# A change to a kernel

A Trainium2 kernel in raw Bass. Each change is traced through the code before it is run; then its result is given, and at the end why.

## The inputs

From the reference program:

~~~python
D_MODEL = 2048
BATCH = 1
SEQ = 256
DEPTH = 1
DEC_BATCH = 8
DEC_SEQ = 1
PAST_LEN = 1024
PAGE_SIZE = 128
N_HEADS = 8
HEAD_DIM = 64
V_DIM = 2 * HEAD_DIM
ATTN_QK = N_HEADS * 2 * HEAD_DIM
ATTN_WIDTH = N_HEADS * V_DIM
D_CONV = 1024
CONV_WIDTH = 3
D_FF = 5632
ROPE_THETA = 500000.0
ROT_DIM = HEAD_DIM // 4
Q_BLOCK = 128
LN_EPS = 1e-5
NEG_INF = -1e30
DEEPNORM_ALPHA = (2.0 * DEPTH) ** 0.25
DEEPNORM_BETA = (8.0 * DEPTH) ** -0.25
SPLIT_SIZES = (ATTN_QK, ATTN_QK, ATTN_WIDTH, D_CONV, D_CONV, D_CONV, D_MODEL, D_MODEL)
SPLIT_OFFSETS = [int(o) for o in np.cumsum(SPLIT_SIZES)[:-1]]
D_IN = int(sum(SPLIT_SIZES))
kernel_name = 'hybrid_diffattn_shortconv_macaron_deepnorm_step'
_drawn_inputs = setup_inputs
def setup_inputs(seed: int = 0) -> dict:
    key = jax.random.key(seed)
    ks = jax.random.split(key, 24)
    n_pages = PAST_LEN // PAGE_SIZE
    n_used = DEC_BATCH * n_pages
    n_pool = n_used + (n_used + 3) // 4
    def nrm(k, shape, scale):
        return jax.random.normal(k, shape, jnp.float32) * scale
    return {
        'x_prompt': nrm(ks[0], (BATCH, SEQ, D_MODEL), 1.0),
        'x_sample': nrm(ks[1], (DEC_BATCH, DEC_SEQ, D_MODEL), 1.0),
        'cache_k': nrm(ks[2], (DEPTH, n_pool, PAGE_SIZE, N_HEADS, V_DIM), 1.0),
        'cache_v': nrm(ks[3], (DEPTH, n_pool, PAGE_SIZE, N_HEADS, V_DIM), 1.0),
        'state_conv': nrm(ks[4], (DEPTH, DEC_BATCH, CONV_WIDTH - 1, D_CONV), 1.0),
        'page_table': jax.random.permutation(ks[5], n_pool)[:n_used].reshape(DEC_BATCH, n_pages).astype(jnp.int32),
        'ln_g': 1.0 + nrm(ks[6], (DEPTH, 3, D_MODEL), 0.02),
        'ln_b': nrm(ks[7], (DEPTH, 3, D_MODEL), 0.02),
        'ffn1_w_gate': nrm(ks[8], (DEPTH, D_MODEL, D_FF), D_MODEL ** -0.5),
        'ffn1_w_up': nrm(ks[9], (DEPTH, D_MODEL, D_FF), D_MODEL ** -0.5),
        'ffn1_w_down': nrm(ks[10], (DEPTH, D_FF, D_MODEL), D_FF ** -0.5 * DEEPNORM_BETA),
        'w_in': nrm(ks[11], (DEPTH, D_MODEL, D_IN), D_MODEL ** -0.5),
        'conv_w': nrm(ks[12], (DEPTH, CONV_WIDTH, D_CONV), CONV_WIDTH ** -0.5),
        'lambda_q1': nrm(ks[13], (DEPTH, HEAD_DIM), 0.1),
        'lambda_k1': nrm(ks[14], (DEPTH, HEAD_DIM), 0.1),
        'lambda_q2': nrm(ks[15], (DEPTH, HEAD_DIM), 0.1),
        'lambda_k2': nrm(ks[16], (DEPTH, HEAD_DIM), 0.1),
        'subln_g': 1.0 + nrm(ks[17], (DEPTH, V_DIM), 0.02),
        'w_attn_out': nrm(ks[18], (DEPTH, ATTN_WIDTH, D_MODEL), ATTN_WIDTH ** -0.5 * DEEPNORM_BETA),
        'w_conv_out': nrm(ks[19], (DEPTH, D_CONV, D_MODEL), D_CONV ** -0.5 * DEEPNORM_BETA),
        'w_o': nrm(ks[20], (DEPTH, D_MODEL, D_MODEL), D_MODEL ** -0.5 * DEEPNORM_BETA),
        'ffn2_w_gate': nrm(ks[21], (DEPTH, D_MODEL, D_FF), D_MODEL ** -0.5),
        'ffn2_w_up': nrm(ks[22], (DEPTH, D_MODEL, D_FF), D_MODEL ** -0.5),
        'ffn2_w_down': nrm(ks[23], (DEPTH, D_FF, D_MODEL), D_FF ** -0.5 * DEEPNORM_BETA),
    }
def setup_inputs(seed=0):
    import zlib
    import numpy as np
    out = dict(_drawn_inputs(seed))
    spreads = {}
    factors = {'lambda_q1': 7.841, 'lambda_k1': 8.0, 'lambda_q2': 7.725, 'lambda_k2': 8.0, 'subln_g': 8.0}
    for name, (base, spread) in spreads.items():
        noise = np.random.default_rng([zlib.crc32(name.encode()), seed]).standard_normal(out[name].shape)
        drawn = base * np.exp(spread * noise) if base else spread * noise
        out[name] = __import__('jax').numpy.asarray(drawn.astype(out[name].dtype))
    for name, factor in factors.items():
        out[name] = (out[name] * factor).astype(out[name].dtype)
    return out
~~~

## The kernel

This version passes the check below. Parts that the changes do not touch are left out, as marked.

~~~python
import itertools
from contextlib import ExitStack, contextmanager
import numpy as np
import concourse.bass as bass
from concourse import mybir
ALU = mybir.AluOpType
ACT = mybir.ActivationFunctionType
F32 = mybir.dt.float32
F32R = mybir.dt.float32r
I32 = mybir.dt.int32
AX = mybir.AxisListType.X
P = 128
D = 2048
T = 256
B = 8
N = T + B
F = 5632
HEADS, HD, VD = 8, 64, 128
DC = 1024
PAGE, PAGES = 128, 8
DT, FT, AT = D // P, F // P, DC // P
KC, MC = 2, 4
RING = 4
LEAD = 3
WARM = 8
WC = MC * P
ALPHA = 2.0 ** 0.25
# ... lines 28 to 40 stand in the diff
NEG = -1e30
ROT = 8
SLOTS = PAGES + 1
PT = 2
PAGE_SLOTS = 9
SEQS = 4
GROUPS = B // SEQS
HEAD_STATS = 22
LATE = DT - MC
# ... lines 50 to 56 left out
    def add(self, by=1):
# ... lines 58 to 84 left out
def program(nc, a, out):
    with ExitStack() as ctx:
# ... lines 87 to 98 left out
        TILE = N * 4
# ... lines 100 to 117 left out
        y_norm = shifted("y_norm", [P, DT, N], F32, x_at + DT * TILE)
# ... lines 119 to 122 left out
        ident = at("ident", [P, P])
        ones = at("ones", [P, P])
# ... lines 125 to 135 left out
        shift = at("shift", [P, N])
        mean_at = top
        mean = at("mean", [P, N])
        mean_sq = at("mean_sq", [P, N])
        rstd = at("rstd", [P, N])
# ... lines 141 to 151 left out
        EVEN, ODD, EARLY = RAW + 6, LATE // 2 * (RAW + 6) + 40, 3328
        NEXT, LOW, PAIR = RAW + 62, 640, 1296
# ... lines 154 to 158 left out
        def raw_tile(t, lo, cols):
            if t < LATE:
                first = 2 * PAIR + EARLY * lo + ODD * (t % 2) + EVEN * (t // 2)
            else:
                pair, k = divmod(t - LATE, KC)
                first = PAIR * pair + LOW * lo + NEXT * k
            return raw[:, first:first + cols]
        def early_columns(lo):
            first = 2 * PAIR + EARLY * lo
# ... lines 168 to 239 left out
        ps = ctx.enter_context(nc.psum_tensor("ps", [P, 8, 512], F32))
# ... lines 241 to 262 left out
        dve_step = sem("dve_step")
# ... lines 264 to 272 left out
        ln_mean = sem("ln_mean")
        ln_mean_sq = sem("ln_mean_sq")
        ln_inverse = sem("ln_inverse")
        ln_spread = sem("ln_spread")
        ln_centred = sem("ln_centred")
        pe_centred = sem("pe_centred")
        ln_spread_copied = sem("ln_spread_copied")
# ... lines 280 to 283 left out
        y_from_act = sem("y_from_act")
        y_from_dve = sem("y_from_dve")
        y_from_pool = sem("y_from_pool")
        ln_mean_copied = sem("ln_mean_copied")
# ... lines 288 to 355 left out
        y_stored = sem("y_stored")
# ... lines 357 to 381 left out
        SOFTMAX = [K_MULT[PAGES_K // 2 - 1] + 2, K_MULT[-1] + 2]
# ... lines 383 to 407 left out
        def _(sp):
            n = Count()
            def chunk(w, k0, col):
                sp.wait_ge(w_lo_ready, n.add())
                s = (n.n - 1) % RING
                src = w[k0 * P:(k0 + KC) * P, bass.ds(col, WC)].rearrange("(k p) n -> p k n", p=P)
                sp.dma_start(w_raw[:, s], src).then_inc(w_landed[s], 16)
            def x_pair(i):
                two = slice(KC * i, KC * (i + 1))
                sp.dma_start(y_norm[:, two], a["x_t"][:, two]).then_inc(x_in[i], 16)
# ... lines 418 to 445 left out
            def page_numbers(order, first, count):
                return nc.values_load_multi_w_load_instructions(
                    page_ids[0:1, order, first:first + count], engines=[mybir.EngineType.SP],
                    min_val=0, max_val=a["cache_k"].shape[1] - 1)[1]
            def page(cache, number, i):
                slot = i % PAGE_SLOTS
                sp.dma_start(kv_ring[:, slot], cache[0, bass.ds(number, 1)].rearrange("a k h e -> (a k) (h e)")
                             ).then_inc(kv_landed[slot], 16)
            numbers = {}
            def pages(x):
                for i, (_, kind, n_) in enumerate(PAGE_ORDER):
                    if PAGE_LOAD[i] != x:
                        continue
                    if i == 0:
                        sp.wait_ge(page_ids_in, 32)
                        sp.wait_ge(ln_mean, 1)
# ... lines 462 to 464 left out
                    if i >= PAGE_SLOTS:
                        _, was, m = PAGE_ORDER[i - PAGE_SLOTS]
                        if was == "k":
                            sp.wait_ge(k_free, m + 1)
                        else:
                            sp.wait_ge(v_free, m // SEQS + 1)
# ... lines 471 to 474 left out
                    chunk(a["w_in"][0], KC * c, p * WC)
                    pages((p - 2) * K_CH + c)
            x = 0
            for _, _, w, col, chunks in PANELS:
                for c in range(chunks):
                    chunk(a[w][0], KC * c, col)
                    pages(x)
                    x += 1
# ... lines 483 to 499 stand in the diff
        def _(pool):
            nc.gpsimd.memset(ones[:], 1.0).then_inc(made, 1)
            nc.gpsimd.memset(ident[:], 0.0).then_inc(made, 1)
            nc.gpsimd.memset(eps[:, 0:1], LN_EPS / ALPHA ** 2).then_inc(made, 1)
            nc.gpsimd.memset(eps[:, 1:2], LN_EPS).then_inc(made, 1)
            nc.gpsimd.memset(pick[:], 0.0).then_inc(made, 1)
            pool.wait_ge(made, 5)
            nc.gpsimd.affine_select(out=ident[:], in_=ident[:], compare_op=ALU.not_equal, fill=1.0, base=0,
                                    pattern=[[-1, P]], channel_multiplier=1).then_inc(made, 1)
            for g in range(GROUPS):
                for part in range(2):
                    if part == 1:
                        pool.wait_ge(made, 7 + 2 * g)
                    nc.gpsimd.affine_select(out=pick[:, g], in_=pick[:, g], compare_op=ALU.not_equal, fill=1.0,
                                            base=-(2 * g + part) * HEADS, pattern=[[-1, HEADS], [-P // SEQS, SEQS]],
# ... lines 515 to 523 left out
            def query(b):
                pool.dma_start(q_bcast[:, b % SEQS], q_scratch[b:b + 1].broadcast_to([P, DC])
                               ).then_inc(qb_landed[b % SEQS], 16)
            def gather_rotated(z):
                for half, c in itertools.product(range(2), range(2)):
                    first = c * HD + half * ROT
                    pool.dma_start(rot[c * HD:(c + 1) * HD, half], z[first:first + ROT, :, 0:T]).then_inc(rot_in, 16)
            def put_back(k, z):
                pool.wait_ge(roped, k)
                for half, c in itertools.product(range(2), range(2)):
                    first = c * HD + half * ROT
                    pool.dma_start(z[first:first + ROT, :, 0:T], rot[c * HD:(c + 1) * HD, half]).then_inc(rot_back, 16)
# ... lines 536 to 554 left out
            pool.wait_ge(ln_mean_copied, 1)
            for i in POOL_CENTRES:
                two = y[:, KC * i:KC * (i + 1)]
                nc.gpsimd.tensor_tensor(two, two, mean[:].rearrange("p (a n) -> p a n", a=1).broadcast_to([P, KC, N]),
                                        ALU.add).then_inc(ln_centred, 1)
            for t in POOL_SHIFTS:
                pool.wait_ge(ln_scaled, (NORMS - 1) * DT + KC * (t // KC + 1))
                nc.gpsimd.tensor_scalar(y_norm[:, t], y_norm[:, t], ln_g[:, NORMS - 1, t:t + 1], ln_b[:, NORMS - 1, t:t + 1],
                                        ALU.mult, ALU.add).then_inc(y_from_pool, 1)
        @block.tensor
        def _(pe):
# ... lines 566 to 579 left out
            def panel_chunk(banks, hi, lo, c, chunks, ready=None, first_bank=None, last_bank=None, by_tile=True):
                pe.wait_ge(w_lo_ready, n.add() + RING)
                s = (n.n - 1) % RING
                if c == 0 and ready is not None:
                    for k in range(KC):
                        pe.wait_ge(*ready(k))
                        for m in range(MC):
                            if k == 0:
                                bank_free(banks, m, first_bank, last_bank)
                            mm = products(banks, s, m, k, hi, lo, k, False)
                    mm.then_inc(w_used, 1)
# ... lines 591 to 593 left out
                if c < chunks - 1 or not by_tile:
                    for k, m in itertools.product(range(KC), range(MC)):
# ... lines 596 to 598 left out
                        mm = products(banks, s, m, k, hi, lo, c * KC + k, last)
                        if last and m < MC - 1:
                            mm.then_inc(tile_done, 1)
                    mm.then_inc(w_used, 1)
                    return
                for m in range(MC):
                    for k in range(KC):
                        kt = c * KC + k
                        mm = products(banks, s, m, k, hi, lo, kt, kt == chunks * KC - 1)
                    mm.then_inc(w_used if m == MC - 1 else tile_done, 1)
# ... lines 609 to 615 left out
            def side_by_side(hi, lo, chunks, ready):
# ... lines 617 to 629 left out
                for k in range(KC):
                    for s in range(1 - k, 2):
# ... lines 632 to 636 left out
                        for m in range(MC):
                            if k == 0:
                                bank_free(s, m, None, None)
                            mm = products(s, s, m, k, hi, lo, k, False)
                        if k == KC - 1:
                            mm.then_inc(w_used, 1)
# ... lines 643 to 645 left out
            def panel_by_tile(banks, hi, lo, chunks):
# ... lines 647 to 652 left out
                for m in range(MC):
                    for c, s in zip((chunks - 2, chunks - 1), slots):
                        for k in range(KC):
                            kt = c * KC + k
                            mm = products(banks, s, m, k, hi, lo, kt, kt == chunks * KC - 1)
                        if m == MC - 1:
                            mm.then_inc(w_used, 1)
                        elif c == chunks - 1:
                            mm.then_inc(tile_done, 1)
# ... lines 662 to 670 left out
            def first_panels(k):
                for banks, c in itertools.product(range(2), range(K_CH)):
# ... lines 673 to 677 left out
                    for m in range(MC):
# ... lines 679 to 681 left out
                        for kk in range(KC):
# ... lines 683 to 687 left out
                            mm = nc.tensor.matmul(acc, wl, hi, start=False, stop=(kt == DT - 1))
                        if m == MC - 1:
                            mm.then_inc(w_used, 1)
                        elif c == K_CH - 1:
                            mm.then_inc(tile_done, 1)
# ... lines 693 to 710 left out
            def all_features(bank, x, start, stop):
                return nc.tensor.matmul(ps[:, bank, 0:N], ones[:], x, start=start, stop=stop)
            def by_block(bank, x, start, stop):
                for j in range(BLOCKS):
                    mm = nc.tensor.matmul(ps[QUARTER * j:QUARTER * (j + 1), bank, 0:BLOCK], ones[:, 0:QUARTER],
                                          x[:, BLOCK * j:BLOCK * (j + 1)], start=start, stop=stop, skip_group_check=True)
                return mm
            def out_and_norm(k, hi, lo, chunks, ready=None):
# ... lines 719 to 732 left out
                by_block(2, y_norm[:, DT - 2], True, False)
                all_features(0, one_sum[:], True, False)
                pe.wait_ge(out_of[1], uses[1](MC))
                by_block(1, y[:, DT - 1], False, True).then_inc(ln_sums, 1)
                pe.wait_ge(ln_partial, 2 * k)
                by_block(2, sq_sum[:], False, False)
                pe.wait_ge(ln_squared, 7 * k)
                by_block(2, y_norm[:, DT - 1], False, True).then_inc(ln_sums, 1)
                all_features(0, y[:, DT - 1], False, True).then_inc(ln_mean, 1)
# ... lines 742 to 752 stand in the diff
                        row = slice(QUARTER * j, QUARTER * j + 1)
# ... lines 754 to 768 stand in the diff
                                             z[:, t, j * P:(j + 1) * P], ident[:])
                mm.then_inc(turned, 1)
            def to_rows():
                nc.tensor.transpose(ps[0:ROWS, 4, 0:P], s_cols[:], ident[:]).then_inc(turned, 1)
            pe.sem_inc(w_used, RING)
            for banks in range(2):
                pe.sem_inc(out_of[banks], MC)
            pe.wait_ge(made, 1)
            for _ in range(WARM):
                nc.tensor.matmul(ps[:, 2 * MC - 1, 0:P], ones[:], ones[:], start=True, stop=True)
            ffn(1, 0, 1)
            first_panels(1)
            def prompt_scores(h):
# ... lines 782 to 786 left out
                if h > NORMED[0][-1]:
                    pe.wait_ge(o_turned, sum(h > heads[-1] for heads in NORMED))
                    pe.wait_ge(o_new_ready, sum(x + new < HEAD[h] for x, new in zip(SOFTMAX, NEW_TOKEN)))
                for c in range(2):
                    q, k = z_q[c * HD:(c + 1) * HD, h], z_k[c * HD:(c + 1) * HD, h]
                    nc.tensor.matmul(ps[:, 4 + c, 0:P], q[:, 0:P], k[:, 0:P], start=True, stop=True)
                    mm = nc.tensor.matmul(ps[:, 4 + c, P:3 * P], q[:, P:T], k[:, 0:T], start=True, stop=True)
                mm.then_inc(sc_done, 1)
            def turn_attention(h):
                pe.wait_ge(at_ready, h + 1)
                for b in range(3):
                    mm = nc.tensor.transpose(ps[:, 4, b * P:(b + 1) * P], attn[:, b], ident[:])
                mm.then_inc(at_turned, 1)
# ... lines 800 to 805 left out
            def turn_out(i):
                pe.wait_ge(o_normed, i + 1)
                for k in range(len(NORMED[i]) * PT):
                    mm = nc.tensor.transpose(ps[:, 4 + k // 4, (k % 4) * P:(k % 4 + 1) * P],
                                             o_tok[:, k // PT, k % PT], ident[:])
                mm.then_inc(o_kept, 1)
            def page_values(step):
# ... lines 813 to 818 left out
                for half in (1, 0) if step == 0 else (0, 1):
                    if step == 0 and half == 0:
                        pe.wait_ge(o_new_ready, 1)
                    for k in range(SEQS):
                        at_page = PAD * (1 - g) + (k * SLOTS + j) * 2 * HEADS
                        rows = slice(k * P // SEQS, (k + 1) * P // SEQS)
                        mm = nc.tensor.matmul(ps[rows, 6 + half], s_flat[:, at_page:at_page + P // SEQS],
                                              kv_ring[:, slots[k], half * WC:(half + 1) * WC],
                                              start=(j == 0), stop=(j == PAGES - 1), skip_group_check=True)
                mm.then_inc(v_free, 1)
            def middle(x):
# ... lines 830 to 834 left out
                if x == LAMBDA_SUM:
                    pe.wait_ge(lam_prod_ready, 2)
                    nc.tensor.matmul(ps[:, 7, 0:2], ones[0:HD, :], lam_prod[:], start=True, stop=True).then_inc(lam_sum, 1)
# ... lines 838 to 855 left out
                for g in range(GROUPS):
                    turn, sums = SOFTMAX_BANKS[g]
                    if x == SOFTMAX[g] - 1:
# ... lines 859 to 861 left out
                        nc.tensor.transpose(ps[0:64, turn, 0:P], s_max[:], ident[:]).then_inc(ss_turned, 1)
                    if x == SOFTMAX[g] + 1:
                        pe.wait_ge(ss_diag, g + 1)
                        nc.tensor.matmul(ps[:, turn, 0:64], ones[0:64], s_diag[:], start=True, stop=True).then_inc(ss_bcast, 1)
                    if x == SOFTMAX[g] + 7:
                        pe.wait_ge(ss_sums, g + 1)
                        nc.tensor.matmul(ps[:, sums, 0:64], ones[:], s_max[:], start=True, stop=True).then_inc(ss_den, 1)
# ... lines 869 to 881 left out
                if x == BY_HEAD:
                    pe.wait_ge(sums_ready, 1)
                    for h in range(HEADS):
                        at_col = (h % MC) * (P - 1)
                        mm = nc.tensor.transpose(ps[:, 6 + h // MC, at_col:at_col + P], s_sums[:, h * VD:(h + 1) * VD], ident[:])
                    mm.then_inc(by_head, 1)
                if x == BY_HEAD + 3:
                    pe.wait_ge(os_square, 1)
                    nc.tensor.matmul(ps[:, 7, 0:B * HEADS], ones[:], o_sqs[:], start=True, stop=True).then_inc(os_sumsq, 1)
# ... lines 891 to 903 left out
        def _(sc):
# ... lines 905 to 908 left out
            def split_hi(times):
                for _ in range(times):
# ... lines 911 to 914 left out
                    nc.scalar.activation(w_hi[:, s], w_raw[:, s], ACT.Copy).then_inc(w_hi_ready, 1)
# ... lines 916 to 938 left out
            def hi_pair(k, i):
                if k == 0:
                    two = slice(KC * i, KC * (i + 1))
                    sc.wait_ge(x_in[i], 16)
                    nc.scalar.activation(x_hi[:, two], y_norm[:, two], ACT.Copy).then_inc(x_hi_ready, 1)
                    return
                for t in range(KC * i, KC * (i + 1)):
                    sc.wait_ge(ln_scaled, (k - 1) * DT + t + 1)
# ... lines 947 to 971 left out
            def h_high(i, done):
                sc.wait_ge(*done)
                nc.scalar.activation(h_hi[:, bass.ds(i * MC, MC)], hid[:], ACT.Copy).then_inc(h_hi_ready, 1)
# ... lines 975 to 996 left out
            def square(tiles):
                nc.scalar.activation(y_norm[:, tiles], y[:, tiles], ACT.Square).then_inc(ln_squared, 1)
            def out_and_norm(k, chunks):
# ... lines 1000 to 1003 left out
                if k < NORMS:
                    nc.scalar.activation(early_columns(0), early_gb(k), ACT.Copy).then_inc(raw_hi_ready, 1)
# ... lines 1006 to 1020 left out
                for m in range(MC):
                    sc.wait_ge(out_of[1], out_n[1](m + 1 - MC))
                    square(slice(DT - MC + m, DT - MC + m + 1))
                if k < NORMS:
                    split_hi(1)
                    nc.scalar.activation(late_columns(0), late_gb(k), ACT.Copy).then_inc(raw_hi_ready, 1)
                    raw_tiles(k, range(LATE, DT))
                    split_hi(1)
                    sc.wait_ge(ln_mean, k)
                    nc.scalar.activation(mean_sq[:], mean[:], ACT.Square).then_inc(ln_mean_sq, 1)
                    split_hi(1)
                    sc.wait_ge(ln_var, k)
                    nc.scalar.activation(rstd[:], sq_sum[:], ACT.Sqrt, bias=eps[:, 0:1]).then_inc(ln_std, 1)
# ... lines 1034 to 1042 left out
                                first_panel_out(0, ACT.Silu, first_gu[:, 0])
                            split_hi(1)
                    split_hi(1)
                    return
                sc.wait_ge(ln_sums, 2 * k - 1)
                by_row = slice(0, BLOCKS * QUARTER)
                nc.scalar.activation(mean_sq[by_row, 0:BLOCK], ps[by_row, 1, 0:BLOCK], ACT.Square, scale=1.0 / D).then_inc(ln_mean_sq, 1)
                sc.wait_ge(ln_var, k)
                nc.scalar.activation(rstd[by_row, 0:BLOCK], sq_sum[by_row, 0:BLOCK], ACT.Sqrt, bias=eps[by_row, 0:1]).then_inc(ln_std, 1)
                sc.wait_ge(ln_mean, k)
                nc.scalar.activation(mean[:], ps[:, 0, 0:N], ACT.Copy, scale=-1.0 / D).then_inc(ln_mean_copied, 1)
                sc.wait_ge(ln_spread, 2)
                nc.scalar.activation(shift[:].rearrange("p (j n) -> p j n", n=BLOCK), ps[:, 1 + MC:2 * MC, 0:BLOCK], ACT.Copy
                                     ).then_inc(ln_spread_copied, 1)
                for t in ACT_SHIFTS:
# ... lines 1058 to 1067 stand in the diff
                nc.scalar.activation(dst, ps[:, bank:bank + 2].rearrange("p b n -> p (b n)"), ACT.Copy).then_inc(tok_ready, 1)
            def sample_rows(dst):
                k = tokens.n = tokens.n + 1
                sc.wait_ge(turned, k)
                nc.scalar.activation(dst, ps[0:ROWS, 4, 0:P], ACT.Copy).then_inc(tok_ready, 1)
            tokens.n = 0
            for k in range(KC):
                sc.dma_start(y_norm[:, k], a["x_t"][:, k]).then_inc(x_in_first if k == 0 else x_in[0], 16)
# ... lines 1076 to 1082 left out
            def prompt_exp(h):
                sc.wait_ge(sc_max, h + 1)
                for part in range(2):
                    for c in range(2):
                        blocks = prob[:, c, 0:1] if part == 0 else prob[:, c, 1:3]
                        i = 2 * part + c
                        nc.scalar.activation(blocks, blocks, ACT.Exp, bias=stats[:, h, 4 + i:5 + i],
                                             accum_out=stats[:, h, 8 + i:9 + i]).then_inc(sc_exp, 1)
            def attention_turned(h):
                sc.wait_ge(at_turned, h + 1)
                nc.scalar.activation(attn_t[:], ps[:, 4, 0:3 * P].rearrange("p (b q) -> p b q", b=3),
                                     ACT.Copy).then_inc(att_ready, 1)
            def prompt_out(h):
# ... lines 1096 to 1099 left out
                for part in range(2):
                    o = ps[:, 5, part * VD:(part + 1) * VD]
                    first = stats[:, h, 12 + 2 * part:13 + 2 * part]
                    nc.scalar.activation(o_tok[:, h - NORMED[i][0], part], o, ACT.Copy, scale=first)
                    nc.scalar.activation(o, o, ACT.Square, scale=first,
                                         accum_out=stats[:, h, 18 + part:19 + part]).then_inc(o_ready, 1)
# ... lines 1106 to 1124 left out
            def sample_columns(z):
                nc.scalar.activation(s_cols[:].rearrange("p (b t) -> p t b", t=AT), z[:, :, T:N], ACT.Copy).then_inc(cols_ready, 1)
# ... lines 1127 to 1129 left out
            for x in range(LEAD, MIDDLE + LEAD):
# ... lines 1131 to 1151 left out
                if x == K_TURN + LEAD + 6:
                    sc.wait_ge(s_roped, 2)
                    sc.dma_start(out["k_sample"].rearrange("b (t d) -> (b t) d", d=P), qk_s[:]).then_inc(k_sample_stored, 16)
                if x == LATE_STORES:
                    sc.wait_ge(rot_back, 2 * ROT_BACK)
                    sc.dma_start(out["k_prompt_t"].rearrange("(t p) n -> p t n", p=P), z_k[:, :, 0:T]).then_inc(k_prompt_stored, 16)
                if x == LATE_STORES + 3:
                    sc.wait_ge(tok_ready, 4)
                    sc.dma_start(out["v_prompt"].rearrange("(j p) e -> p j e", p=P), v_tok[:]).then_inc(kv_stored, 16)
                if x == V_TURN + LEAD + 1:
                    tokens(v_tok[:, 0], 4)
                    tokens(v_tok[:, 1], 6)
                    nc.scalar.activation(v_new[:], z_v[:, :, T:N], ACT.Copy).then_inc(v_new_ready, 1)
                if x == V_TURN + LEAD + 2:
                    sc.wait_ge(v_new_ready, 1)
                    sc.dma_start(out["v_sample_t"], v_new[:]).then_inc(kv_stored, 16)
# ... lines 1168 to 1173 left out
                for i, heads in enumerate(NORMED):
# ... lines 1175 to 1178 left out
                    if x == NORM[i] + LEAD + 2:
                        sc.wait_ge(o_kept, i + 1)
                        nc.scalar.activation(
                            o_all[:, heads[0]:heads[-1] + 1, 0:T],
                            ps[:, 4:6].rearrange("p b n -> p (b n)")[:, 0:len(heads) * T].rearrange("p (h n) -> p h n", n=T),
                            ACT.Copy, scale=subln[:]).then_inc(o_turned, 1)
# ... lines 1185 to 1189 left out
                if x == SOFTMAX[1] + 12:
                    sc.wait_ge(ss_attn, 2)
                    sc.wait_ge(v_free, PAGES)
                    nc.scalar.activation(s_rows, s_attn(1), ACT.Copy).then_inc(ss_kept, 1)
                if x == CONV + 4:
                    sc.wait_ge(conv_new_ready, 4)
                    nc.scalar.activation(conv_last[:], u[:, :, T - 2:T], ACT.Copy).then_inc(conv_last_ready, 1)
# ... lines 1197 to 1200 left out
                for half in range(2):
                    if x == CONV + 20 + half:
                        sc.wait_ge(conv_done, half + 1)
                        four = slice(MC * half, MC * (half + 1))
                        nc.scalar.activation(yc_hi[:, four], conv_o[:, four], ACT.Copy).then_inc(conv_hi, 1)
# ... lines 1206 to 1212 left out
                if x == BY_HEAD + 5:
                    sc.wait_ge(seqs_out, 1)
                    nc.scalar.activation(o_sqs[:].rearrange("p (h b) -> p h b", b=B), o_all[:, :, T:N], ACT.Square).then_inc(os_square, 1)
# ... lines 1216 to 1220 left out
                if t >= 0:
# ... lines 1222 to 1227 left out
                    nc.scalar.activation(o_hi[:, t:t + KC], o_all[:, t:t + KC], ACT.Copy).then_inc(o_hi_ready, 1)
# ... lines 1229 to 1240 left out
        def _(v):
# ... lines 1242 to 1246 left out
            def then(ins):
                ins.then_inc(dve_step, 1)
                v.wait_ge(dve_step, own.add())
# ... lines 1250 to 1264 left out
            def residual(t0, shifted=False):
                part = y[:, bass.ds(t0, MC)]
# ... lines 1267 to 1278 left out
            def over_tiles(x, tiles):
                return x.rearrange("p (a n) -> p a n", a=1).broadcast_to([P, tiles, N])
# ... lines 1281 to 1286 left out
            def centre(i):
                two = y[:, KC * i:KC * (i + 1)]
# ... lines 1289 to 1307 left out
            def lo_pair(k, i):
                if k == 0:
                    two = slice(KC * i, KC * (i + 1))
# ... lines 1311 to 1314 left out
                for t in range(KC * i, KC * (i + 1)):
                    v.wait_ge(ln_out, (k - 1) * DT + t + 1)
# ... lines 1317 to 1339 left out
            def norm_and_apply(k, chunks, factor):
# ... lines 1341 to 1345 left out
                sum_four(sq_sum, y_norm, 3 * MC).then_inc(ln_partial, 1)
                split_lo(2)
                v.wait_ge(ln_sums, 2 * k)
                V.tensor_scalar(mean[:], ps[:, MC, 0:N], 1.0 / D, None, ALU.mult).then_inc(ln_mean, 1)
# ... lines 1350 to 1356 left out
                v.wait_ge(ln_mean, k)
# ... lines 1358 to 1375 left out
            def first_panel_out(banks, dst):
# ... lines 1377 to 1382 left out
                V.tensor_tensor(dst, acc[:, :, 0:N], over_tiles(rstd[:], MC), ALU.mult).then_inc(out_of[banks], MC)
# ... lines 1384 to 1388 left out
            def out_and_norm(k, chunks, factor):
# ... lines 1390 to 1395 left out
                sum_four(one_sum, y, 0, first=True).then_inc(ln_first, 1)
# ... lines 1397 to 1399 left out
                V.tensor_tensor(y[:, 0:MC], y[:, 0:MC], over_tiles(shift[:], MC), ALU.subtract).then_inc(ln_shifted, 1)
# ... lines 1401 to 1412 left out
                for p in range(1, 3):
# ... lines 1414 to 1422 left out
                    then(sum_four(sq_sum, y_norm, MC * p))
# ... lines 1424 to 1431 left out
                def add_squares(m, signal=None):
                    v.wait_ge(ln_squared, 7 * k - 3 + m)
                    ins = V.tensor_tensor(sq_sum[:], sq_sum[:], y_norm[:, DT - MC + m], ALU.add)
                    if signal is None:
                        then(ins)
                    else:
                        ins.then_inc(signal, 1)
                def add_sums(m):
# ... lines 1440 to 1443 left out
                    ins = V.tensor_tensor(one_sum[:], one_sum[:], y[:, DT - MC + m], ALU.add)
                    if m < MC - 2:
                        then(ins)
                    else:
                        ins.then_inc(ln_partial, 1)
                    if m == 1:
                        add_squares(0)
                residual_panel(1, chunks, 3 * MC, factor, after=add_sums)
                v.wait_ge(ln_sums, 2 * k)
                v.wait_ge(ln_mean_sq, k)
                by_row = slice(0, BLOCKS * QUARTER)
                V.scalar_tensor_tensor(sq_sum[by_row, 0:BLOCK], ps[by_row, 2, 0:BLOCK], 1.0 / D, mean_sq[by_row, 0:BLOCK],
                                       ALU.mult, ALU.subtract).then_inc(ln_var, 1)
# ... lines 1457 to 1465 stand in the diff
                        v.wait_ge(ln_centred, POOL_CENTRES.index(i) + 1)
                    elif i in PE_CENTRES:
                        j = PE_CENTRES.index(i)
                        v.wait_ge(pe_centred, j + 1)
                        first, second = CENTRE_BANKS[j % 2]
                        v.wait_ge(ln_spread_copied, 1)
                        centred = ps[:, first:second + 1:second - first, 0:N]
                        inverse = shift[:].rearrange("p (j n) -> p j n", n=BLOCK)
                    V.tensor_tensor(y_norm[:, two].rearrange("p a (j n) -> p a j n", n=BLOCK),
                                    centred.rearrange("p a (j n) -> p a j n", n=BLOCK),
                                    inverse.rearrange("p (a j) n -> p a j n", a=1).broadcast_to([P, KC, BLOCKS, BLOCK]),
                                    ALU.mult).then_inc(ln_scaled, KC)
                v.wait_ge(ln_scaled, k * DT)
                for t in DVE_SHIFTS:
                    V.tensor_scalar(y_norm[:, t], y_norm[:, t], ln_g[:, k - 1, t:t + 1], ln_b[:, k - 1, t:t + 1],
                                    ALU.mult, ALU.add).then_inc(y_from_dve, 1)
# ... lines 1482 to 1554 left out
            def rope_prompt():
                for f in range(2):
                    ins = V.tensor_tensor(rot_t[:, f], rot[:], rot_cs[:, f].rearrange("p (a n) -> p a n", a=1)
# ... lines 1558 to 1582 left out
            def prompt_attn(h):
# ... lines 1584 to 1590 left out
                for i, b in ((0, slice(0, 1)), (1, slice(1, 3))):
                    ins = V.scalar_tensor_tensor(attn[:, b].rearrange("p b k -> p (b k)"),
# ... lines 1593 to 1596 left out
            def head_norm(i):
                heads = slice(NORMED[i][0], NORMED[i][-1] + 1)
                v.wait_ge(o_std, i + 1)
                rstd = stats[:, heads, 20:22]
# ... lines 1601 to 1621 left out
            def softmax(x, g):
                first = SOFTMAX[g]
# ... lines 1624 to 1660 left out
            def conv(x):
                taps = [conv_state[:, :, :, 0], conv_state[:, :, :, 1], u[:, :, T:N]]
                for half in range(2):
# ... lines 1664 to 1673 left out
                    for back in (1, 2):
                        if x == CONV + 5 + 4 * back + 2 * half:
                            for t in range(MC * half, MC * (half + 1)):
                                ins = V.scalar_tensor_tensor(conv_o[:, t, back:T], u[:, t, 0:T - back], conv_w[:, 2 - back, t:t + 1],
# ... lines 1678 to 1686 left out
                if x == CONV + 2:
                    V.tensor_copy(conv_new[:, :, :, 0], conv_state[:, :, :, 1]).then_inc(conv_new_ready, 1)
                    V.tensor_copy(conv_new[:, :, :, 1], u[:, :, T:N]).then_inc(conv_new_ready, 1)
                    for j in range(3):
                        ins = V.tensor_tensor(conv_t[:, j], taps[j],
# ... lines 1692 to 1707 left out
            for x in range(LEAD, MIDDLE + LEAD):
# ... lines 1709 to 1762 left out
                if x == BY_HEAD + LEAD + 1:
                    v.wait_ge(by_head, 1)
                    v.wait_ge(o_new_ready, 2)
                    for four in range(2):
                        heads = slice(MC * four, MC * (four + 1))
                        sums = ps[:, 6 + four].rearrange("p (h k g x s) -> p x s h g k", h=MC, k=SEQS, g=GROUPS, x=2)[:, 0, MC * four]
                        o = o_all[:, heads, T:N].rearrange("p h (g k) -> p h g k", k=SEQS)
                        ins = V.tensor_tensor(o, sums, o_new[:, heads].rearrange("p h (g k) -> p h g k", k=SEQS), ALU.add)
                    ins.then_inc(seqs_out, 1)
                if x == BY_HEAD + 8:
                    v.wait_ge(os_std, 1)
                    then(V.reciprocal(o_sqs[:], o_sqs[:]))
                    V.scalar_tensor_tensor(o_all[:, :, T:N], o_all[:, :, T:N], subln[:],
                                           o_sqs[:].rearrange("p (h b) -> p h b", b=B), ALU.mult, ALU.mult).then_inc(o_scaled, 1)
# ... lines 1777 to 1795 left out
                    V.tensor_tensor(m_lo[:, four], sig_conv[:, four], m_hi[:, four].bitcast(F32), ALU.subtract).then_inc(m_ready, 1)
            out_and_norm(2, K_CH, 1.0 / ALPHA)
            ffn(2, norm=3)
def rope_tables():
    inv = np.power(np.float32(500000.0), -np.arange(0, 2 * ROT, 2, dtype=np.float32) / np.float32(2 * ROT))
    ang = (np.arange(PAGE * PAGES + 1, dtype=np.float32)[:, None] * inv.astype(np.float32)).astype(np.float32)
    both = np.stack([np.cos(ang), np.sin(ang)]).astype(np.float32)
    prompt = np.broadcast_to(both[:, :T].transpose(2, 0, 1)[None, :, None], (2, ROT, HEADS, 2, T)).reshape(P, 2, T)
# ... lines 1804 to 1810 stand in the diff
    from concourse.bass_utils import run_bass_kernel_spmd
    x = {k: np.asarray(v) for k, v in inputs.items()}
    feats = lambda v, t: v.reshape(-1, t, P).transpose(2, 0, 1)
    arrays = {k: x[k] for k in _PLAIN}
    arrays |= {
        "x_t": np.concatenate([x["x_prompt"][0], x["x_sample"][:, 0]]).T.reshape(DT, P, N).transpose(1, 0, 2),
        "page_table": x["page_table"].reshape(1, -1),
        "page_table_by_step": x["page_table"].reshape(B // SEQS, SEQS, PAGES).transpose(0, 2, 1).reshape(1, -1),
        "ln_g": feats(x["ln_g"], DT), "ln_b": feats(x["ln_b"], DT), "conv_w": feats(x["conv_w"], AT),
        "state_conv": x["state_conv"][0].reshape(B, 2, AT, P).transpose(3, 2, 0, 1),
        "rope_prompt": rope_tables()[0], "rope_sample": rope_tables()[1],
        "subln_g": x["subln_g"].reshape(P, 1),
        "lambdas": np.concatenate([x["lambda_" + k] for k in ("q1", "k1", "q2", "k2")]).T,
    }
    nc = bacc.Bacc("TRN2", target_bir_lowering=False, num_devices=1)
    feed, args, outs = {}, {}, {}
    for name, v in arrays.items():
        v = np.ascontiguousarray(v)
        feed["in_" + name] = v
        args[name] = nc.dram_tensor("in_" + name, v.shape, mybir.dt.from_np(v.dtype), kind="ExternalInput").ap()
    for name, shape in _OUTS.items():
        outs[name] = nc.dram_tensor("out_" + name, shape, F32, kind="ExternalOutput").ap()
# ... lines 1833 to 1839 stand in the diff
            r["conv_prompt_t"].transpose(2, 1, 0).reshape(1, 1, 2, DC),
            r["k_sample"].reshape(1, B, 1, *heads), r["v_sample_t"].transpose(2, 1, 0).reshape(1, B, 1, *heads),
            r["conv_sample_t"].transpose(2, 3, 1, 0).reshape(1, B, 2, DC))
~~~

## The check

Each version is built for the chip and then run in the instruction-level simulator with its race detector on. The run must end, and the outputs must be finite and agree with the reference within bounds. A version can fail by a data race, a semaphore race, a deadlock, NaN or inf, wrong values, a read of memory that it has not written, or a refusal by the build. The simulator fills memory that was never written with NaN and refuses most reads of bytes that still belong to an earlier tile. The race detector takes semaphore waits and drains, with what follows from them, as order. Queue order serves between TensorE's matmuls and transposes, except in the row-tile case below; on another engine it does not order a compute instruction's write after an earlier compute instruction's read, whatever the distance. It also counts as data races, when nothing orders them, two engines on one PSUM bank and 32-partition quadrant, reads included; two matmuls from different row tiles of one tiling mode into one bank and quadrant; and two Pool instructions in which different Q7 cores both read or both write the same 16 partitions, the cores being counted from each operand's start partition. A wait on an engine's compute instruction covers its earlier compute instructions. Most reads of SBUF or PSUM bytes last written under another tensor's name are refused, padding included.

## Change 1, to the kernel above

~~~diff
--- before.py
+++ after.py
@@ -28,13 +28,14 @@
 LN_EPS = 1e-5
 NORMS = 3
 PAIRS = DT // KC
-POOL_CENTRES = (1, 3, 5, 7)
-PE_CENTRES = (2, 4, 6)
-CENTRE_BANKS = (0, 4), (6, 7)
+POOL_CENTRES = (1, 3, 4)
+PE_CENTRES = (2, 5, 7)
+DVE_CENTRES = (0, 6)
+CENTRE_BANKS = (4, 5), (6, 7)
 BLOCKS, BLOCK, QUARTER = 3, 88, 32
-ACT_SHIFTS = (0, 1, 2, 3, 4, 5, 6, 7, 10, 11, 12)
-POOL_SHIFTS = (8, 9, 13)
-DVE_SHIFTS = (14, 15)
+ACT_SHIFTS = (0, 1, 2, 3, 4, 5, 6, 8, 10, 12)
+POOL_SHIFTS = (7, 9, 11, 13, 14)
+DVE_SHIFTS = (15,)
 ROWS = B * AT
 LAMBDA_INIT = 0.8 - 0.6
 SCALE = HD ** -0.5
@@ -483,17 +484,15 @@
             out_proj(a["w_attn_out"][0], A_CH)
             out_proj(a["w_o"][0], K_CH)
             ffn(a["ffn2_w_gate"][0], a["ffn2_w_up"][0], a["ffn2_w_down"][0])
-            y_out = out["y_t"].rearrange("(t p) n -> p t n", p=P)
-            for i in range(PAIRS - 2):
-                two = slice(KC * i, KC * (i + 1))
-                if KC * i in POOL_SHIFTS:
-                    sp.wait_ge(y_from_pool, POOL_SHIFTS.index(KC * i) + KC)
-                else:
-                    sp.wait_ge(y_from_act, ACT_SHIFTS.index(KC * i) + KC)
-                sp.dma_start(y_out[:, two], y_norm[:, two]).then_inc(y_stored, 16)
-            sp.wait_ge(y_from_dve, len(DVE_SHIFTS))
-            sp.dma_start(y_out[:, DT - KC:DT], y_norm[:, DT - KC:DT]).then_inc(y_stored, 16)
-            sp.wait_ge(y_stored, 16 * PAIRS)
+            y_out = out["y_t"]
+            stores = [slice(0, 1), slice(1, KC)] + [slice(KC * i, KC * (i + 1)) for i in range(1, PAIRS - 1)]
+            for part in stores:
+                sp.wait_ge(y_from_act, sum(t < part.stop for t in ACT_SHIFTS))
+                from_pool = sum(t < part.stop for t in POOL_SHIFTS)
+                if from_pool > 0:
+                    sp.wait_ge(y_from_pool, from_pool)
+                sp.dma_start(y_out[:, part], y_norm[:, part]).then_inc(y_stored, 16)
+            sp.wait_ge(y_stored, 16 * (len(stores) + 1))
             sp.wait_ge(kv_stored, 16 * 2)
             sp.wait_ge(conv_stored, 16 * 2)
         @block.gpsimd
@@ -742,11 +741,9 @@
                 def keep(i, a):
                     nc.tensor.matmul(ps[:, CENTRE_BANKS[i % 2][a], 0:N], ident[:], y[:, KC * PE_CENTRES[i] + a],
                                      start=True, stop=False)
-                def less_mean(i):
-                    for a in range(KC):
-                        mm = nc.tensor.matmul(ps[:, CENTRE_BANKS[i % 2][a], 0:N], ident[:], mean[:], start=False, stop=True)
-                    mm.then_inc(pe_centred, 1)
-                keep(0, 1)
+                def less_mean(i, a):
+                    return nc.tensor.matmul(ps[:, CENTRE_BANKS[i % 2][a], 0:N], ident[:], mean[:], start=False, stop=True)
+                keep(0, 0)
                 pe.wait_ge(ln_inverse, 1)
                 for first in (1, 1 + MC):
                     for j in range(BLOCKS):
@@ -754,15 +751,17 @@
                         mm = nc.tensor.matmul(ps[:, first + j, 0:BLOCK], ones[row], rstd[row, 0:BLOCK], start=True, stop=True)
                     mm.then_inc(ln_spread, 1)
                 pe.wait_ge(ln_mean_copied, 1)
-                keep(0, 0)
-                less_mean(0)
+                less_mean(0, 0)
                 pe.wait_ge(ln_spread_copied, 1)
+                keep(0, 1)
+                less_mean(0, 1).then_inc(pe_centred, 1)
                 for i in range(1, len(PE_CENTRES)):
                     if i >= 2:
                         pe.wait_ge(ln_scaled, (NORMS - 1) * DT + KC * (PE_CENTRES[i - 2] + 1))
                     for a in range(KC):
                         keep(i, a)
-                    less_mean(i)
+                    less_mean(i, 0)
+                    less_mean(i, 1).then_inc(pe_centred, 1)
             def to_tokens(z, j, bank):
                 for t in range(AT):
                     mm = nc.tensor.transpose(ps[:, bank + t // 4, (t % 4) * P:(t % 4 + 1) * P],
@@ -1058,10 +1057,10 @@
                     sc.wait_ge(ln_scaled, (k - 1) * DT + KC * (t // KC + 1))
                     nc.scalar.activation(y_norm[:, t], y_norm[:, t], ACT.Identity, bias=ln_b[:, k - 1, t:t + 1],
                                          scale=ln_g[:, k - 1, t:t + 1]).then_inc(y_from_act, 1)
-                two = slice(DT - 2 * KC, DT - KC)
-                sc.wait_ge(y_from_act, len(ACT_SHIFTS))
+                two = slice(DT - KC, DT)
                 sc.wait_ge(y_from_pool, len(POOL_SHIFTS))
-                sc.dma_start(out["y_t"].rearrange("(t p) n -> p t n", p=P)[:, two], y_norm[:, two]).then_inc(y_stored, 16)
+                sc.wait_ge(y_from_dve, len(DVE_SHIFTS))
+                sc.dma_start(out["y_t"][:, two], y_norm[:, two]).then_inc(y_stored, 16)
             def tokens(dst, bank):
                 k = tokens.n = tokens.n + 1
                 sc.wait_ge(turned, k)
@@ -1457,9 +1456,14 @@
                 v.wait_ge(ln_std, k)
                 V.reciprocal(rstd[by_row, 0:BLOCK], rstd[by_row, 0:BLOCK]).then_inc(ln_inverse, 1)
                 v.wait_ge(ln_mean_copied, 1)
-                then(V.tensor_tensor(y[:, 0:KC], y[:, 0:KC], over_tiles(mean[:], KC), ALU.add))
+                def less_mean(i):
+                    two = y[:, KC * i:KC * (i + 1)]
+                    then(V.scalar_tensor_tensor(two, over_tiles(ps[:, 0, 0:N], KC), -1.0 / D, two, ALU.mult, ALU.add))
+                less_mean(DVE_CENTRES[0])
                 v.wait_ge(ln_spread, 1)
                 for i in range(PAIRS):
+                    if i == PE_CENTRES[0]:
+                        less_mean(DVE_CENTRES[1])
                     two = slice(KC * i, KC * (i + 1))
                     centred, inverse = y[:, two], ps[:, 1:1 + BLOCKS, 0:BLOCK]
                     if i in POOL_CENTRES:
@@ -1804,7 +1808,7 @@
     return prompt, np.broadcast_to(both[:, -1], (ROWS, 2, ROT))
 _PLAIN = ["cache_k", "cache_v", "ffn1_w_gate", "ffn1_w_up", "ffn1_w_down", "w_in", "w_attn_out", "w_conv_out",
           "w_o", "ffn2_w_gate", "ffn2_w_up", "ffn2_w_down"]
-_OUTS = {"y_t": (D, N), "k_prompt_t": (DC, T), "v_prompt": (T, DC), "k_sample": (B, DC), "v_sample_t": (P, AT, B),
+_OUTS = {"y_t": (P, DT, N), "k_prompt_t": (DC, T), "v_prompt": (T, DC), "k_sample": (B, DC), "v_sample_t": (P, AT, B),
          "conv_prompt_t": (P, AT, 2), "conv_sample_t": (P, AT, B, 2)}
 def kernel(**inputs):
     import concourse.bacc as bacc
@@ -1833,7 +1837,7 @@
     program(nc, args, outs)
     r = run_bass_kernel_spmd(nc, [feed], core_ids=[0]).results[0]
     r = {k: r["out_" + k] for k in _OUTS}
-    yt = r["y_t"].T
+    yt = r["y_t"].transpose(2, 1, 0).reshape(N, D)
     heads = (HEADS, VD)
     return (yt[:T].reshape(1, T, D), yt[T:].reshape(B, 1, D),
             r["k_prompt_t"].T.reshape(1, 1, T, *heads), r["v_prompt"].reshape(1, 1, T, *heads),
~~~

### Trace

1. The hunks in order.
- Constants: POOL_CENTRES (1,3,4), PE_CENTRES (2,5,7), DVE_CENTRES (0,6), CENTRE_BANKS (4,5),(6,7); the shift tiles are redistributed.
- SP stores: `y_out` unrearranged, `stores` list, waits on y_from_act and y_from_pool, final y_stored count.
- PE: `less_mean(i, a)` per bank; `keep(0, 0)` into bank 4 early; `keep(0, 1)` into bank 5 after ln_spread_copied.
- ACT store: tiles 14 and 15, waits on y_from_pool and y_from_dve.
- DVE: new `less_mean`, a scalar_tensor_tensor reading `ps[:, 0, 0:N]` for pairs 0 and 6.
- `y_t` becomes (P, DT, N); the host transpose follows.

2. Coverage. Pairs: Pool 1,3,4; PE 2,5,7; DVE 0,6. All eight appear once. Tiles: ACT 0-6, 8, 10, 12; Pool 7, 9, 11, 13, 14; DVE 15. All sixteen appear once.

3. SP stores. `stores` holds 0:1, 1:2, then 2:4 up to 12:14, eight in all. ACT counts for stops 1, 2, 4, 6, 8, 10, 12, 14 are 1, 2, 4, 6, 7, 8, 9, 10. Pool counts are 0, 0, 0, 0, 1, 2, 3, 4. For 6:8, tile 6 is ACT's seventh and tile 7 Pool's first. For 12:14, tile 12 is ACT's tenth and tile 13 Pool's fourth. Each tile is covered. y_stored receives 8 × 16 from SP and 16 from ACT, 144, and the wait is `16 * (len(stores) + 1)` = 144, met only when all have landed.

4. ACT store. Tile 14 is Pool's fifth shift, `len(POOL_SHIFTS)` = 5. Tile 15 is DVE's only one. The removed y_from_act wait guarded tile 12, which SP now stores under its own wait. On the host, [p, t, n] transposed to [n, t, p] gives feature t·128 + p, the inverse of the `x_t` layout.

5. Bank 4. `keep(0, 0)` takes over bank 4 at the place where the old `keep(0, 1)` wrote it. It reads `y[:, 4]` instead of `y[:, 5]`. PE has waited for ln_partial at 2k, raised by DVE's last add_sums, after the early residual panels, so tile 4 is final. `less_mean(0, 0)` adds `mean` after `pe.wait_ge(ln_mean_copied, 1)`. The spread matmuls between them write banks 1-3 and 5-7, so the written bits of bank 4 survive.

6. Bank 5. The second spread writes `ps[:, 5:8, 0:BLOCK]` and ACT copies it to `shift`. Could `keep(0, 1)` meet that read? `pe.wait_ge(ln_spread_copied, 1)` stands before it, which also orders it after the row-tiled spread writes. Banks 6 and 7 for i = 1 follow the same wait.

7. Reuse for i = 2. Pair 7 goes to banks 4 and 5 after `ln_scaled` ≥ 32 + 2·(2+1) = 38, DVE's multiply of pair 2, which is the reader of those banks. DVE reads `ps[:, 4:6:1]` and `ps[:, 6:8:1]` after pe_centred 1, 2, 3. PE's third group needs 38, which needs only pe_centred 1; there is no cycle.

8. Bank 0. DVE now reads it while ACT once did alone. ACT's copy increments ln_mean_copied and `v.wait_ge(ln_mean_copied, 1)` precedes both DVE reads. That wait also carries PE's `all_features(0, y[:, DT - 1], False, True).then_inc(ln_mean, 1)`, through `sc.wait_ge(ln_mean, k)`. With CENTRE_BANKS changed, no printed PE line writes bank 0 afterwards. The collision suspicion closes on that wait.

9. The y ranges. DVE writes y[0:2] and y[12:14] in place. Earlier readers of tiles 12 and 13 are ACT's squares and DVE's add_sums. ACT's squares precede its mean copy, so the ln_mean_copied wait covers them. DVE's add_sums of tiles 12 and 13 (m = 0, 1) end in `then(ins)`. Pool writes y[2:4], y[6:8], y[8:10] after ln_mean_copied, and PE's keep reads tiles 4, 5, 10, 11, 14, 15; the sets are disjoint. y_norm writes for pair 7 follow PE's `by_block` reads through `v.wait_ge(ln_sums, 2 * k)`. Each `less_mean` is wrapped in `then`, so the later multiply reads it in order.

10. Value. The op computes (sum × −1/D) + y, equal to the old `y + mean` with `mean` = −sum/D. Pair 6 is centred at i = 2 and consumed at i = 6 from `y[:, two]` with the inverse in banks 1-3, which nothing overwrites.

11. Legality of the new operand. One tensor input is in PSUM, and the Trainium skill, PSUM — Partial Sum Buffer, allows a VectorE instruction at most one; the scalar is an immediate and `two` is in SBUF. `over_tiles` on `ps[:, 0, 0:N]` gives [128, 2, 264] with a zero step in the middle. `two` is [128, 2, 264]. The shapes agree, with two free dimensions each. Is a three-dimensional operand refused by scalar_tensor_tensor? The Trainium skill does not say what the limit is. In the code, `V.scalar_tensor_tensor(o_all[:, :, T:N], o_all[:, :, T:N], subln[:], o_sqs...)` takes [P, 8, 8] strided operands for output and both inputs, so two free dimensions are accepted. The prompt_attn call flattens its operand, which shows nothing against this. A zero-step PSUM read occurs in the multiply's `inverse` broadcast, there on tensor_tensor. The combination of both is new, and no printed line forbids it.

12. Pool. Its centring runs 1, 3, 4 and DVE waits `POOL_CENTRES.index(i) + 1` = 1, 2, 3. Shift waits: tile 7 needs 32 + 8 = 40, tile 9 needs 42, tiles 11, 13, 14 need 44, 46, 48. These come after all three centrings in Pool's program, so DVE is never starved. All ln_scaled increments in the final norm come from DVE in steps of 2. Consecutive Pool operands start at partition 0 and span 128, so each core stays on its own partitions. `ln_g[:, 2, t:t + 1]` pointers only change index.

13. Neighbours. DVE's shift of tile 15 follows `v.wait_ge(ln_scaled, k * DT)` = 48. ACT's shift of tile 12 waits for 46. The line joining PE's `out_and_norm` to this tail is left out, as is part of the residual code.

14. Weighing. No fault was found in counts, banks, layout or waits. The riskiest new accesses are the DVE reads of bank 0, closed by `v.wait_ge(ln_mean_copied, 1)`, and the PE write to bank 5, closed by `pe.wait_ge(ln_spread_copied, 1)`. What stays possible is a refusal of the broadcast PSUM operand of step 11, or a race in omitted lines. The forecast is that this version passes.

Verdict before the run: it passes the check (chance of passing: 82 in 100).

### Result

The version passed the check.

## Why change 1 passed

A near version failed with a data race:

~~~text
PsumBankConflict: PSUM bank conflict (core 0): DVE READ(ps) and the earlier Activation READ(ps) both use PSUM bank 0, partitions 0-31, and nothing orders them: the earlier instruction is Activation instruction #1164 and engine DVE is only synchronized with Activation instructions through #1163.
Prior Instruction I-18693 : ACT Activation wait:S[ln_mean]>=3 out=[dt.float32@mean_71_set:[[264, 128], [1, 264]]] in=[dt.float32@ps_set:[[4096, 128], [1, 264]], 0, -0.00048828125, 0] func=ActivationFunctionType.Copy  update:S[ln_mean_copied]++1
[cut]
~~~

From that version to this one (the hunks that bear on the fault; 5 others are left out):

~~~diff
--- before.py
+++ after.py
@@ -1454,5 +1456,5 @@
                 v.wait_ge(ln_std, k)
                 V.reciprocal(rstd[by_row, 0:BLOCK], rstd[by_row, 0:BLOCK]).then_inc(ln_inverse, 1)
-                v.wait_ge(ln_mean, k)
+                v.wait_ge(ln_mean_copied, 1)
                 def less_mean(i):
                     two = y[:, KC * i:KC * (i + 1)]
~~~

The exposed place is PSUM bank 0. It holds the feature sums begun by `all_features(0, one_sum[:], True, False)` and completed by `all_features(0, y[:, DT - 1], False, True).then_inc(ln_mean, 1)`. ACT copies them out with `scale=-1.0 / D`, and the change adds a second reader, DVE's `less_mean` on `ps[:, 0, 0:N]`.

The deciding rule comes from the check and the message: two engines on one bank and 32-partition quadrant need an order, reads included. The Trainium skill, PSUM — Partial Sum Buffer, reports the same collision measured on trn2, where colliding readers mostly get wrong data.

The line that keeps it right is `v.wait_ge(ln_mean_copied, 1)`. It already stood in the kernel, and it precedes both `less_mean` calls. ACT's copy raises that semaphore on completion.

The near version had `v.wait_ge(ln_mean, k)` there. That orders DVE after PE's write only, and ACT's copy waits on the same count (`wait:S[ln_mean]>=3`), so both readers are released together. The message names I-18693, the Copy into `mean` with scale -0.00048828125 = −1/2048. DVE was synchronised through Activation #1163, likely the Sqrt behind `v.wait_ge(ln_std, k)`, one short of #1164. The DVE instruction is cut from the message; it is likely `less_mean(DVE_CENTRES[0])`. Behaviour on a chip: not run.

The trace in hindsight. The forecast was right. Step 8 decided it by closing bank 0 on `v.wait_ge(ln_mean_copied, 1)`, the line the near version lacks. One clause there is false: "while ACT once did alone". With the old `CENTRE_BANKS = (0, 4), (6, 7)`, DVE also read bank 0, as `centred` for pairs 2 and 6, after `pe_centred`. The counts hold on recount: 144 for `y_stored`; 38, 40, 42, 44, 46, 48 for `ln_scaled`. Step 5 rested on left-out lines for which instruction brings `ln_partial` to 2k. Step 11 rested on analogy with other instructions. It also calls both inputs of the `o_all` call strided, but the second, `o_sqs[:].rearrange("p (h b) -> p h b", b=B)`, is the whole tensor in contiguous order; only the `o_all[:, :, T:N]` operands are strided. The result settles, for build and simulator, the broadcast PSUM operand of step 11 and the omitted lines of step 13.

To carry over. When a change gives a PSUM bank a second reading engine, check that waits or drains, with what follows from them, order the new reader against the other reader's instruction, as here the wait on the semaphore raised by that instruction. A wait on the matmul that filled the bank releases both readers together.
